# A change to a kernel

A Trainium2 kernel in raw Bass. Each change is traced through the code before it is run; then its result is given, and at the end why.

## The inputs

From the reference program:

~~~python
D_MODEL = 1024
BATCH = 1
SEQ = 256
DEPTH = 2
EPS = 1e-6
GLA_HEADS = 4
GLA_DK = 128
GLA_DV = 256
GLA_GATE_RANK = 16
GLA_GATE_TAU = 16.0
GLA_CHUNK = 64
GLA_PROJ = GLA_HEADS * (2 * GLA_DK + 2 * GLA_DV) + GLA_GATE_RANK
SWA_HEADS = 16
SWA_KV_HEADS = 4
SWA_GROUP = SWA_HEADS // SWA_KV_HEADS
SWA_HEAD_DIM = 64
SWA_WINDOW = 128
SWA_BLOCK = 128
ROT_DIM = SWA_HEAD_DIM // 4
ROPE_THETA = 500000.0
PEER_HEADS = 8
PEER_N_KEYS = 128
PEER_EXPERTS = PEER_N_KEYS * PEER_N_KEYS
PEER_TOPK = 16
PEER_QDIM = 256
PEER_BLOCK = 128
CHUNK = 64
Q_BLOCK = 128
D_FF = 4 * D_MODEL
A_HEADS = 4
A_DQK = 128
A_DV = D_MODEL // A_HEADS
B_HEADS = 8
B_NOPE = 128
B_ROPE = 64
B_VDIM = D_MODEL // B_HEADS
B_QLORA = 384
B_KVLORA = 256
ROPE_THETA_2 = 10000.0
N_A = DEPTH // 2
N_B = DEPTH - N_A
A_PROJ = A_HEADS * (2 * A_DQK + A_DV) + D_MODEL + 2 * A_HEADS
_drawn_inputs = setup_inputs
def setup_inputs(seed=0):
    out = dict(first_inputs(seed))
    for name, value in second_inputs(seed + 1).items():
        if name != "x":
            out[name + "_2"] = value
    return out
def setup_inputs(seed=0):
    import zlib
    import numpy as np
    out = dict(_drawn_inputs(seed))
    spreads = {}
    factors = {'norm_g': 3.314,
     'gla_b_g2': 4.359,
     'gla_norm_g': 7.062,
     'kv_mod_b': 6.407,
     'kv_norm_g': 8.0,
     'swa_sinks': 8.0,
     'mod_b_2': 2.682,
     'norm_g_2': 3.094,
     'a_head_norm_2': 8.0,
     'b_q_norm_2': 8.0,
     'kv_mod_b_2': 8.0,
     'kv_norm_2': 8.0,
     'kv_lora_norm_2': 8.0}
    for name, (base, spread) in spreads.items():
        noise = np.random.default_rng([zlib.crc32(name.encode()), seed]).standard_normal(out[name].shape)
        drawn = base * np.exp(spread * noise) if base else spread * noise
        out[name] = __import__('jax').numpy.asarray(drawn.astype(out[name].dtype))
    for name, factor in factors.items():
        out[name] = (out[name] * factor).astype(out[name].dtype)
    return out
~~~

## The kernel

This version passes the check below. Parts that the changes do not touch are left out, as marked.

~~~python
from contextlib import ExitStack
import numpy as np
import concourse.bass as bass
from concourse import mybir
from concourse.alu_op_type import AluOpType as ALU
ACT = mybir.ActivationFunctionType
AX = mybir.AxisListType.X
F32 = mybir.dt.float32
I32 = mybir.dt.int32
U32 = mybir.dt.uint32
F32R = mybir.dt.float32r
FP16 = mybir.dt.float16
# ... lines 13 to 19 left out
RING = 2
# ... lines 21 to 52 left out
        PLAIN.append((PLAIN[-1] if PLAIN else 0) + (_name not in SPLIT))
TILES = 128
TILE0 = {}
_at = 0
for _name, _n in PLAN:
    if _name in SPLIT:
        TILE0[_name] = _at
        _at += 2 * _n
STRIPS = 28
FIRST_STRIPS = 7
LOOP_STRIPS = 4
MOD1 = [0, 6]
KVMOD1 = 12
MOD2 = [14, 20]
KVMOD2 = 26
SH1, SC1, G1, SH2, SC2, G2 = range(6)
V_STRIPS = [[7, 8, 12, 13], [14, 15, 16, 17]]
SIDE_STRIPS = {"swa": [9, 10, 11], "ml": [18, 19, 21], "ff_0": [20, 26, 27, 22], "mla": [23, 24, 25]}
ORDER = (list(range(FIRST_STRIPS)) + V_STRIPS[0] + SIDE_STRIPS["swa"] + V_STRIPS[1] + SIDE_STRIPS["ml"]
         + SIDE_STRIPS["ff_0"] + SIDE_STRIPS["mla"])
assert sorted(ORDER) == list(range(STRIPS))
PLACE = [ORDER.index(n) for n in range(STRIPS)]
V_FIRST = [PLACE[V_STRIPS[l][0]] for l in range(2)]
SIDE = sum(SIDE_STRIPS.values(), [])
COLS = {}
N_COLS = 0
for _name, _n in [("mod_b", STRIPS * 8), ("norm1", 32), ("kvn1", 8), ("fin", 8),
                  ("norm2", 64), ("kvn2", 8), ("b_g2", 4), ("qn", 3), ("kvl", 2), ("pos", 4)]:
    COLS[_name] = N_COLS
    N_COLS += _n
COLS_POS = COLS["pos"]
N_COLS -= 4
ROWS = {}
N_ROWS = 0
for _name, _n in [("sinks", 16), ("gates_b", 8), ("inv", ROT1 + ROT2), ("gla_norm", DV), ("head_norm", D)]:
    ROWS[_name] = N_ROWS
# ... lines 89 to 96 stand in the diff
TWO_PI_A = 6.28125
TWO_PI_B = float(np.float32(round((TWO_PI - TWO_PI_A) * 2**21) / 2**21))
TWO_PI_C = float(np.float32(TWO_PI - TWO_PI_A - TWO_PI_B))
def build(nc, io, marks):
    new_marks = {}
    with ExitStack() as ctx:
        def sb(name, shape, dt=F32):
            return ctx.enter_context(nc.sbuf_tensor(name, shape, dt))
        def sem(name):
            return ctx.enter_context(nc.semaphore(name))
        with ExitStack() as scope:
            scope.enter_context(nc.sbuf_tensor("mlp_room", [P, MLP_ROOM], F32))
            mlp_hi, mlp_lo = (scope.enter_context(nc.sbuf_tensor(n, [P, DC, SEQ], F32R)) for n in ("mlp_hi", "mlp_lo"))
            hid_hi, hid_lo = (scope.enter_context(nc.sbuf_tensor(n, [P, FF // P, SEQ], F32R)) for n in ("hid_hi", "hid_lo"))
        def over_gate(name, at_):
            with ExitStack() as scope:
                scope.enter_context(nc.sbuf_tensor(f"{name}_room", [P, at_], F32))
                return scope.enter_context(nc.sbuf_tensor(name, [P, DC, SEQ], F32R))
        Y_AT, LAYER_AT, GLA_Y_AT, SWA_OWN_AT, SWA_KV_AT, ML_AT, MLA_Y_AT, GLA_LO_AT = 4096, 6144, 15392, 14336, 26816, 19696, 10880, 29088
        yT_lo = over_gate("yT_lo", Y_AT)
        gla_y, swa_y, ml_y, mla_y = (over_gate(n, at_) for n, at_ in (("gla_y", GLA_Y_AT), ("swa_y", LAYER_AT),
                                                                      ("ml_y", LAYER_AT), ("mla_y", MLA_Y_AT)))
        kv_hi, kv_lo, own_hi = (over_gate(n, at_) for n, at_ in (("kv_hi", SWA_KV_AT), ("kv_lo", LAYER_AT),
                                                                 ("own_hi", SWA_OWN_AT)))
        ml_hi, ml_lo = (over_gate(n, at_) for n, at_ in (("ml_hi", ML_AT), ("ml_lo", ML_AT + DC * SEQ)))
        gla_hi, gla_lo = over_gate("gla_hi", Y_AT), over_gate("gla_lo", GLA_LO_AT)
        gate = sb("gate", [P, KEYS * SEQ])
        ring = sb("ring", [P, RING, SLAB])
        small = sb("small", [P, 4224])
        cols = sb("cols", [P, N_COLS])
        rows = sb("rows", [P, N_ROWS_KEPT])
        subk = sb("subk", [P, 2, 2, KEYS])
        w_gates = sb("w_gates", [P, DC, 8])
        modc = sb("modc", [P, STRIPS, 8])
        strip_part = sb("strip_part", [P, 8])
        scale_c = sb("scale_c", [P, 8])
# ... lines 133 to 139 left out
        after = sb("after", [P, 2 * P])
# ... lines 141 to 148 left out
        u_part = sb("u_part", [P, 2, SEQ])
# ... lines 150 to 188 left out
        slab_landed = [[sem(f"slab_landed{j}_{e}") for e in range(2)] for j in range(RING)]
# ... lines 190 to 206 left out
        u_drained, u_copied, u_added = sem("u_drained"), sem("u_copied"), sem("u_added")
# ... lines 208 to 226 left out
            def wait_ge(self, semaphore, value):
                if self.seen.get(id(semaphore), 0) < value:
                    self.seen[id(semaphore)] = value
                    self.eng.wait_ge(semaphore, value)
# ... lines 231 to 259 left out
        def first_loads_sync(sp):
            sp.dma_start(c_row, io["c_rows"][0].partition_broadcast(P)).then_inc(c_landed, 16)
            sp.dma_start(c2_row, io["c_rows"][1:2]).then_inc(c_landed, 16)
            sp.dma_start(cols[:, :], io["cols"]).then_inc(cols_landed, 16)
            sp.dma_start(x[:, :, :], io["x"]).then_inc(x_landed, 16)
            for c in range(DC):
                if c == DC // 2:
                    sp.dma_start(gla_wgl, io["w_gl"]).then_inc(gla_in_landed, 16)
                    sp.dma_start(gla_wg2[0:16], io["w_g2"]).then_inc(gla_in_landed, 16)
                sp.dma_start(shift_mod[:, c, :], io["mod"][PLACE[MOD1[0] + SH1] * DC + c]).then_inc(shift_landed[c], 16)
# ... lines 270 to 309 left out
        def strip_loads_gpsimd(pool, l):
# ... lines 311 to 313 left out
            pool.wait_ge(u_drained, (l + 1) * 68)
# ... lines 315 to 319 left out
            with pool.Fori(1, LOOP_STRIPS) as i:
# ... lines 321 to 374 left out
        def row_store(v, name, bank, dst=row):
# ... lines 376 to 387 left out
        def stats_scalar(a, name, after, src=None, n=D, parts=NT):
# ... lines 389 to 460 left out
        def turn_tensor(t, name, src, ready, bank=0, chunks=DC):
# ... lines 462 to 474 left out
        def turn_tiles_tensor(t, name, src, ready, bank=0):
# ... lines 476 to 500 left out
        def slab(t, s):
            for e in range(2):
                t.eng.wait_ge(slab_landed[s % RING][e], 16 * (s // RING + 1))
            return ring[:, s % RING, :]
        def gemm_T(t, name, weights, blocks, chunks, src, ready, bank=0, nbanks=4):
            per = min(blocks, 4 if chunks == 3 else SLAB // (chunks * P))
            for b in range(blocks):
                s = START[weights] + b // per
                w = slab(t, s) if b % per == 0 else ring[:, s % RING, :]
# ... lines 510 to 525 left out
        def gemm_M(t, name, weights, chunks, per, width, src, ready, bank=0, last_by_tile=False):
# ... lines 527 to 532 left out
            def product(c, nb, i):
# ... lines 534 to 536 left out
                return nc.tensor.matmul(ps[:, bank + 2 * nb + i, 0:n], src[:, c, i * P:(i + 1) * P],
                                        ring[:, s % RING, at:at + n], start=(c == 0), stop=(c == chunks - 1))
# ... lines 539 to 577 left out
        def tile_gemm_M(t, name, weights, slabs, hi, lo, hi_mark, lo_mark, banks, width=D, last_by_tile=False):
# ... lines 579 to 629 left out
            if not last_by_tile:
                b, n, end = tiles - 1, per - 1, (nbs - 1, NT - 1)
# ... lines 632 to 637 left out
                for nb, i in places:
                    ins = product(b, split_hi, lo, n, nb, i)
                    if (nb, i) != end:
                        full(ins, nb, i)
                ins.then_inc(hi_free, 1)
                full(product(b, split_lo, hi, n, *end), *end)
# ... lines 644 to 660 left out
        def turned_hi_scalar(a, name, dst, bank=0):
# ... lines 662 to 665 left out
        def turned_lo_vector(v, name, dst, hi, bank=0):
# ... lines 667 to 694 left out
        def stat_col(s, kind, i, nb=0):
# ... lines 696 to 743 left out
        def added_vector(v, name, i, nb, returned=0, rstd=None):
# ... lines 745 to 753 left out
        def tile_residual_vector(v, name, norm, s, bank=0, returned=0):
# ... lines 755 to 1247 left out
                    passes(split_hi, "lo", lo).then_inc(hi_free, 1)
                    passes(split_lo, "hi", hi, range(DC - 1, DC)).then_inc(lo_free, 1)
                if b % 2:
                    new_marks[f"{name}.full{b // 2}"] = ("L", 2 + tile + 1)
                    free[bk] = [f"{name}.out{b // 2}"]
        def peer_score_tensor(t, l):
            split_gemm_T(t, f"pq{l}", f"peer_q{l}", 2 * PEER_H, hT_hi, hT_lo)
            for i in range(NT):
                for g in range(2 * PEER_H):
                    bk = 4 + (4 * i + g // 4) % 4
                    if g % 4 == 0:
                        for mark in free[bk]:
                            t.wait_ge(*when(mark))
                        t.wait_ge(*when(f"pq{l}.out{min(7, 2 * (g // 4) + 1)}"))
                    ins = nc.tensor.matmul(ps[:, bk, (g % 4) * KEYS:(g % 4 + 1) * KEYS], peer_qT[:, g, i * P:(i + 1) * P],
                                           subk[:, l, g % 2, :], start=True, stop=True)
                    if g % 4 == 3:
                        ins.then_inc(tensor_steps, t.step(f"sc{l}.full{i}{g // 4}"))
                        free[bk] = [f"sc{l}.out{i}{g // 4}"]
            for b in range(4):
                for mark in free[b]:
                    t.wait_ge(*when(mark))
            first_tile = TILE0[f"u{l}"]
            def u_slab(i, j):
                t.eng.wait_ge(u_drained, i * 8 + (l * 68 + j + 1))
                for e in range(2):
                    tile = first_tile + 2 * j + e
                    out = ps[:, j % 4, e * SEQ:(e + 1) * SEQ]
                    t.eng.wait_ge(hi_made, i * 16 + (tile + 1))
                    for part in (hT_hi, hT_lo):
                        for c in range(DC):
                            nc.tensor.matmul(out, split_hi[:, e, c * P:(c + 1) * P], part[:, c, :],
                                             start=(part is hT_hi and c == 0), stop=False)
                    t.eng.wait_ge(lo_made, i * 16 + (tile + 1))
                    for c in range(DC):
                        ins = nc.tensor.matmul(out, split_lo[:, e, c * P:(c + 1) * P], hT_hi[:, c, :],
                                               start=False, stop=(c == DC - 1))
# ... lines 1285 to 1291 stand in the diff
                tile = first_tile + 2 * j + e
                bank = (2 * j + e) % 4
                t.eng.wait_ge(hi_made, i * 16 + (tile + 1))
                for c in range(DC):
                    nc.tensor.matmul(ps[:, bank, :].rearrange("p (a n) -> p a n", a=2), split_hi[:, e, c * P:(c + 1) * P],
                                     h_parts[:, :, c, :], start=(c == 0), stop=False, skip_group_check=True)
                t.eng.wait_ge(lo_made, i * 16 + (tile + 1))
                for c in range(DC):
                    ins = nc.tensor.matmul(ps[:, bank, SEQ:2 * SEQ], split_lo[:, e, c * P:(c + 1) * P], hT_hi[:, c, :],
                                           start=False, stop=(c == DC - 1), skip_group_check=True)
# ... lines 1302 to 1316 stand in the diff
        def split_hi_scalar(a, name, i, j, e, per=4):
            tile = TILE0[name] + 2 * j + e
            s = START[name] + j
            slot = s % RING
            if name in ("v0", "v1"):
                a.eng.wait_ge(lo_free, i * (2 * per) + (tile + 1))
                nc.scalar.activation(gate_hi[:, e, :], at(gate, i, 2 * per * SEQ, (2 * j + e) * SEQ, SEQ), ACT.Copy)
            a.eng.wait_ge(slab_landed[slot][e], i * (8 * per) + 16 * (s // RING + 1))
            a.eng.wait_ge(hi_free, i * (2 * per) + (tile + 1))
            nc.scalar.activation(split_hi[:, e, :], ring[:, slot, e * D:(e + 1) * D], ACT.Copy).then_inc(hi_made, 1)
        def split_lo_gpsimd(g, name, slabs):
            for j in range(slabs):
                for e in range(2):
                    tile = TILE0[name] + 2 * j + e
                    g.wait_ge(lo_made, tile)
                    g.wait_ge(hi_made, tile + 1)
                    g.wait_ge(lo_free, tile + 1)
                    nc.gpsimd.tensor_tensor(split_lo[:, e, :], ring[:, (START[name] + j) % RING, e * D:(e + 1) * D],
                                            split_hi[:, e, :].bitcast(F32), ALU.subtract).then_inc(lo_made, 1)
        def routes_gpsimd(g, l):
            g.eng.wait_ge(routes_cleared[l], 16 * CLEARS)
            routes = io["routes"][l].rearrange("a p t -> (a p t)").unsqueeze(1)
            for b in range(BATCHES):
                g.wait_ge(*when(f"weights{l}.{b}"))
                for hh in range(PER):
                    g.wait_ge(routes_added, 16 * TOPK * ((l * BATCHES + b) * PER + hh))
                    for k in range(TOPK):
                        n = hh * TOPK + k
                        g.eng.indirect_dma_start(
                            out=routes,
                            out_offset=bass.IndirectOffsetOnAxis(ap=r_index[:, b, n:n + 1].bitcast(U32), axis=0),
                            in_=r_weight[:, b, n:n + 1], in_offset=None, compute_op=ALU.add) \
                            .then_inc(routes_added, 16)
            g.wait_ge(routes_added, 16 * HK * (l + 1))
            g.wait_ge(*when(f"sel{l}.turned"))
            for slab in range(ROUTE_RING):
                g.eng.dma_start(route_in[slab], routes_of(l, slab)).then_inc(first_routes_landed, 16)
# ... lines 1354 to 1357 left out
        def split_lo_vector(v, name, i, j, e):
# ... lines 1359 to 1364 left out
            nc.vector.tensor_tensor(split_lo[:, e, :], ring[:, (START[name] + j) % RING, e * D:(e + 1) * D],
                                    split_hi[:, e, :].bitcast(F32), ALU.subtract).then_inc(lo_made, 1)
        def peer_score_scalar(a, l):
            tile_norm_scalar(a, f"n2_{l}", ("gla_out", "swa_out")[l],
                             lambda: split_hi_scalar(a, f"peer_q{l}", 0, 0, 0))
            a.wait_ge(x_kept, 64 * (l + 1))
            for c in range(DC):
                chunk_scalar(a, f"n2_{l}", hT_hi, c, 4, scale_c, MOD1[l] + SH2, f"pq{l}.hi{c}")
            split_hi_scalar(a, f"peer_q{l}", 0, 0, 1)
            for g in range(8):
                for e in range(2):
                    if g < 7:
                        split_hi_scalar(a, f"peer_q{l}", 0, g + 1, e)
                a.wait_ge(*when(f"pq{l}.full{g}"))
                nc.scalar.activation(peer_qT[:, 2 * g:2 * g + 2, :].rearrange("p a b -> p (a b)"),
                                     ps[:, g % 4, :], ACT.Copy).then_inc(scalar_steps, a.step(f"pq{l}.out{g}"))
            for j in range(4):
                nc.scalar.activation(stat[:, 60 + j:61 + j], zeros[:, 0:1], ACT.Copy).then_inc(u_drained, 1)
            for i in range(NT):
                if i:
                    for e in range(2):
                        split_hi_scalar(a, f"u{l}", 0, 0, e, 8)
                    if l:
                        a.wait_ge(*when(f"side{SIDE.index(MOD1[1] + G2) * DC + DC - 1}"))
                    else:
                        a.eng.wait_ge(first_mod_used, FIRST_CHUNKS + (FIRST_STRIPS - 2) * DC)
                for g in range(4):
                    a.wait_ge(*when(f"sc{l}.full{i}{g}"))
                    nc.scalar.activation(scores[:, i, 4 * g:4 * g + 4, :].rearrange("p a b -> p (a b)"),
                                         ps[:, 4 + g, :], ACT.Copy).then_inc(scalar_steps, a.step(f"sc{l}.out{i}{g}"))
            def drain(i, j):
                a.eng.wait_ge(lo_free, i * 16 + (TILE0[f"u{l}"] + 2 * j + 4))
                nc.scalar.activation(at(gate, i, 16 * SEQ, 2 * j * SEQ, 2 * SEQ), ps[:, j % 4, :], ACT.Gelu) \
                    .then_inc(u_drained, 1)
            def late_copy(i, j):
                a.eng.wait_ge(lo_free, i * 16 + (TILE0[f"u{l}"] + 2 * j + 4))
                a.eng.wait_ge(u_drained, i * 8 + (l * 68 + j + 4))
# ... lines 1402 to 1408 stand in the diff
                a.wait_ge(*when(f"chosen{l}.{b}"))
                w = r_weight[:, b, :] if b < BATCHES else e_sel[:, 2, :]
                nc.scalar.activation(w, w, ACT.Exp) \
                    .then_inc(scalar_steps, a.step(f"weights{l}.exp{b}"))
            for s in range(64):
                i, j = s // 8, s % 8
                if s:
                    for e in range(2):
# ... lines 1417 to 1429 stand in the diff
            slot = START[f"v{l}"] % RING
            def first_hi(e):
                a.eng.wait_ge(slab_landed[slot][e], 16 * (START[f"v{l}"] // RING + 1))
                a.eng.wait_ge(hi_free, first_tile + e + 1)
                nc.scalar.activation(split_hi[:, e, :], ring[:, slot, e * D:(e + 1) * D], ACT.Copy).then_inc(hi_made, 1)
            first_hi(0)
            a.eng.wait_ge(banks_free, (2 * l + 1) * GROUPS + 2)
            a.wait_ge(routes_merged, 64 * l + 1)
            route_load_scalar(a, l, ROUTE_RING)
            a.eng.wait_ge(hi_free, first_tile + 2)
            for e in range(2):
                nc.scalar.activation(gate_hi[:, e, :], gate[:, e * SEQ:(e + 1) * SEQ], ACT.Copy) \
                    .then_inc(scalar_steps, a.step(f"v{l}.gate_hi{e}"))
            late_copy(7, 7)
            first_hi(1)
            late_gelu(7, 7)
            a.seen.clear()
        def top16(v, src, left, vals, idx):
            nc.vector.max(vals[:, 0:8], src).then_inc(vector_steps, v.step())
            v.wait_ge(vector_steps, v.n)
            nc.vector.max_index(idx[:, 0:8], vals[:, 0:8], src).then_inc(vector_steps, v.step())
            nc.vector.match_replace(left, vals[:, 0:8], src, -3.0e38).then_inc(vector_steps, v.step())
            v.wait_ge(vector_steps, v.n)
            nc.vector.max(vals[:, 8:16], left).then_inc(vector_steps, v.step())
            v.wait_ge(vector_steps, v.n)
            nc.vector.max_index(idx[:, 8:16], vals[:, 8:16], left).then_inc(vector_steps, v.step())
        def peer_choose_vector(v, l):
            tile_norm_vector(v, f"n2_{l}")
            if l:
                side_strip_made(v, MOD1[1] + SC2)
            else:
                first_strip_made(v, SC2)
            scale_vector(v, f"n2_{l}", scale_c, col("norm1", 2 * l + 1), MOD1[l] + SC2)
            v.wait_ge(vector_steps, v.n)
            less_splits_vector(v, f"peer_q{l}", 0, 1)
            for b in range(DC // 2):
# ... lines 1466 to 1483 left out
            paced.through(EXP_AT[BATCHES] + 1)
            assert paced.weighed == BATCHES
            weights_vector(v, l, BATCHES, e_sel[:, 2, :], PEER_H)
            paced.through(TURN_AT + 1)
            selected_vector(v, l, paced)
            paced.through(ROUTES_FROM)
            for slab in range(ROUTES_FROM, 64):
                group = 2 * l * GROUPS + slab - ROUTES_FROM
                routes_group_vector(v, group)
                paced.through(slab + 1)
                if slab == ROUTES_FROM + 1:
                    v.eng.wait_ge(u_drained, l * 68 + 4 + 32)
                if slab > ROUTES_FROM:
# ... lines 1497 to 1532 left out
            nc.vector.tensor_tensor(pairs(hot_c[r]), of_key(0, KEYS), of_token(1, KEYS),
                                    ALU.is_equal).then_inc(hot_cols, 1)
            v.eng.wait_ge(hot_equal, n + 1)
            for m in reversed(range(W_PARTS)):
                ins = nc.vector.tensor_tensor(pairs(hot_r[r][m]), equal, of_token(2 + m, HALF), ALU.mult)
            ins.then_inc(hot_rows, 1)
        def hot_merge_vector(v, n):
            odd, g = n // GROUPS % 2, n % GROUPS
            v.eng.wait_ge(routes_full, n + 1)
            dst = gate[:, :].rearrange("p (n t) -> p n t", t=SEQ)[:, odd * HALF:(odd + 1) * HALF,
                                                                 P + GROUP * g:P + GROUP * (g + 1)]
            nc.vector.scalar_tensor_tensor(out=dst, in0=ps[:, 5 + n % 2, :].rearrange("p (t n) -> p n t", t=GROUP),
                                           scalar=1.0 / W_SCALE, in1=dst, op0=ALU.mult, op1=ALU.mult) \
                .then_inc(banks_free, 1)
        def routes_group_tensor(t, n):
            t.eng.wait_ge(hot_rows, n + 1)
            t.eng.wait_ge(hot_cols, n + 1)
            t.eng.wait_ge(banks_free, n + 1)
            for k in range(GROUP):
                for m in range(W_PARTS):
                    ins = nc.tensor.matmul(ps[:, 5 + n % 2, k * HALF:(k + 1) * HALF], hot_c[n % 2][:, k, :],
                                           hot_r[n % 2][m][:, k, :], start=(m == 0), stop=(m == W_PARTS - 1))
            ins.then_inc(routes_full, 1)
        def peer_turn_tensor(t, l):
            t.wait_ge(*when(f"weights{l}.{BATCHES}"))
            for mark in free[4]:
                t.wait_ge(*when(mark))
            for part in range(3):
                ins = nc.tensor.transpose(ps[:, 4, part * P:(part + 1) * P], e_sel[:, part, :], ident[:, :])
            ins.then_inc(tensor_steps, t.step(f"sel{l}.turned"))
            free[4] = [f"selT{l}"]
        class UTiles:
            def __init__(self, v, l):
                self.v, self.l, self.tile, self.spent, self.weighed = v, l, 2 * POOL_SLABS, 0.0, 0
            def one(self):
                v, l, (slab, e) = self.v, self.l, divmod(self.tile, 2)
# ... lines 1569 to 1576 stand in the diff
                    self.weighed += 1
# ... lines 1578 to 1584 stand in the diff
                    self.spent -= share
            def through(self, slab):
                while self.tile < 2 * slab:
                    self.one()
            def chosen(self, b):
                assert self.tile <= max(2 * EXP_AT[b], 2 * POOL_SLABS), (b, self.tile)
        def choose_batch_vector(v, l, i, b, paced):
            w = r_weight[:, b, :] if i == 0 else e_sel[:, 2, b * ROWS_B:(b + 1) * ROWS_B]
            v.wait_ge(*when(f"sc{l}.out{i}{b}"))
            for q in range(2 * PER):
                top16(v, scores[:, i, 2 * PER * b + q, :], cand2, top_v[:, q, :], top_i[:, q, :])
                paced.after(1.57)
            v.wait_ge(vector_steps, v.n)
            nc.vector.tensor_copy(top_if, top_i).then_inc(vector_steps, v.step())
            sides = top_v.rearrange("p (h q) k -> p h q k", q=2)
            half = TOPK // 2
            nc.vector.tensor_tensor(
                cand.rearrange("p h (a b) -> p h a b", b=TOPK),
                sides[:, :, 0, 0:half].unsqueeze(3).to_broadcast([P, PER, half, TOPK]),
                sides[:, :, 1, :].unsqueeze(2).to_broadcast([P, PER, half, TOPK]), ALU.add) \
                .then_inc(vector_steps, v.step())
            v.wait_ge(vector_steps, v.n)
            nc.vector.tensor_tensor(cand[:, :, CELLS - half:], sides[:, :, 0, half:],
                                    sides[:, :, 1, 0:1].to_broadcast([P, PER, half]), ALU.add) \
                .then_inc(vector_steps, v.step())
            paced.after(0.8)
            for hh in range(PER):
                n = hh * TOPK
                v.wait_ge(vector_steps, v.n)
                top16(v, cand[:, hh, :], cand2, w[:, n:n + TOPK], c_i[:, n:n + TOPK])
                paced.after(1.57)
            if i == 0:
                less_than_best_vector(v, l, b, w, PER, paced)
            v.wait_ge(vector_steps, v.n)
            nc.vector.tensor_copy(c_cell, c_i).then_inc(vector_steps, v.step())
            for part, (op, bits, scalar, op0, op1) in enumerate((
# ... lines 1621 to 1651 left out
            v.wait_ge(vector_steps, v.n)
            nc.vector.scalar_tensor_tensor(out=c_pf, in0=e_part[:, 0, :], scalar=float(KEYS), in1=e_part[:, 1, :],
                                           op0=ALU.mult, op1=ALU.add).then_inc(vector_steps, v.step())
            v.wait_ge(vector_steps, v.n)
            nc.vector.tensor_scalar(r_index[:, b, :], c_pf, float(P), token[:, 0:1], ALU.mult, ALU.add) \
                .then_inc(vector_steps, v.step())
        def less_than_best_vector(v, l, b, w, heads, paced):
            w = w.rearrange("p (h k) -> p h k", k=TOPK)
            big = stat[:, 0:heads]
            v.wait_ge(vector_steps, v.n)
            nc.vector.tensor_copy(big.unsqueeze(2), w[:, :, 0:1]).then_inc(vector_steps, v.step())
            v.wait_ge(vector_steps, v.n)
            nc.vector.tensor_tensor(w, w, big.unsqueeze(2).to_broadcast([P, heads, TOPK]), ALU.subtract) \
                .then_inc(vector_steps, v.step(f"chosen{l}.{b}"))
            paced.chosen(b)
            paced.after(0.4)
        def weights_vector(v, l, b, w, heads):
            w = w.rearrange("p (h k) -> p h k", k=TOPK)
            big, part = stat[:, 0:heads], stat[:, 16:16 + heads]
            v.wait_ge(*when(f"weights{l}.exp{b}"))
            nc.vector.tensor_reduce(big, w, AX, ALU.add).then_inc(vector_steps, v.step())
            v.wait_ge(vector_steps, v.n)
            nc.vector.reciprocal(part, big).then_inc(vector_steps, v.step())
            v.wait_ge(vector_steps, v.n)
            nc.vector.tensor_tensor(w, w, part.unsqueeze(2).to_broadcast([P, heads, TOPK]), ALU.mult) \
                .then_inc(vector_steps, v.step(f"weights{l}.{b}"))
        def at(ap2d, i, step, off, n):
            if isinstance(i, int):
                return ap2d[:, i * step + off:i * step + off + n]
            return ap2d[:, bass.ds(i * step + off, n)]
        def routes_merge_vector(v, l, slab):
            if slab < ROUTE_RING:
                v.wait_ge(first_routes_landed, 16 * ROUTE_RING * (l + 1))
            else:
                v.wait_ge(route_landed[slab % ROUTE_RING], 16 * (15 * l + slab // ROUTE_RING))
            v.wait_ge(u_drained, 68 * l + 4 + slab + 1)
# ... lines 1688 to 1697 stand in the diff
            def less(e):
                v.eng.wait_ge(hi_made, first_tile + e + 1)
                v.eng.wait_ge(lo_free, first_tile + e + 1)
                nc.vector.tensor_tensor(split_lo[:, e, :], ring[:, slot, e * D:(e + 1) * D],
                                        split_hi[:, e, :].bitcast(F32), ALU.subtract).then_inc(lo_made, 1)
            less(0)
            for e in range(2):
# ... lines 1705 to 1711 stand in the diff
            for k in STRIP_CHUNKS[j]:
                strip_chunk_vector(v, l, i - 4, k)
            if j == 7:
                strip_store_vector(v, l, i - 4)
        def peer_routes_vector(v, l):
            groups = (2 * l + 1) * GROUPS
            routes_merge_vector(v, l, 0)
            first_slab_vector(v, l)
            routes_group_vector(v, groups)
            routes_merge_vector(v, l, 1)
            for slab in range(1, 64):
                if slab < 63:
                    routes_merge_vector(v, l, slab + 1)
                if slab < 32 and slab % 2 == 0:
                    routes_group_vector(v, groups + slab // 2)
                for e in range(2):
                    split_lo_vector(v, f"v{l}", slab // 8, slab % 8, e)
                if slab < 32 and slab % 2:
                    if slab == 1:
                        v.eng.wait_ge(u_drained, (l + 1) * 68)
                    hot_merge_vector(v, groups + slab // 2)
                if slab >= 32:
                    strip_part_vector(v, l, slab // 8, slab % 8)
                if slab == 31:
                    v.eng.wait_ge(lo_free, TILE0[f"v{l}"] + 2 + LAYER // SEQ)
                    if l == 0:
                        first_strip_made(v, G2)
                    row_from_col(v, f"g2_{l}", modc[:, PLACE[MOD1[l] + G2], :], 5, "V")
                if slab == 57:
                    row_store(v, f"g2_{l}", 5)
                if l and slab == 58:
                    row_from_col(v, "fin", col("fin"), 5, "V")
                if l and slab == 61:
                    row_store(v, "fin", 5, fin_row)
            v.seen.clear()
        def peer_out_tensor(t, l):
            first_tile = TILE0[f"v{l}"]
            def first_slab():
                for e in range(2):
                    t.eng.wait_ge(hi_made, first_tile + e + 1)
# ... lines 1752 to 1758 stand in the diff
                            if w is split_lo:
                                t.eng.wait_ge(lo_made, first_tile + e + 1)
                            for n in range(NT):
                                ins = product(e, w, g, n, nb, e == 0 and (w, g) == (split_hi, gate_hi))
                                if nb and g is gate_lo and n == NT - 1:
                                    ins.then_inc(hi_free, 1)
                    ins.then_inc(lo_free, 1)
            def body(i):
                for j in range(8):
                    if isinstance(i, int) and i == j == 0:
                        first_slab()
                        continue
                    if isinstance(i, int) and i < 4 and j % 2:
                        routes_group_tensor(t, (2 * l + 1) * GROUPS + 4 * i + j // 2)
                    if l and isinstance(i, int) and (i, j) == (7, 4):
                        row_from_col(t, "fin", None, 5, "T")
                    if isinstance(i, int) and i == j == 7:
                        last_slab()
                        continue
                    for e in range(2):
                        tile = first_tile + 2 * j + e
                        t.eng.wait_ge(hi_made, i * 16 + (tile + 1))
                        for w, g in ((split_hi, gate_hi), (split_hi, gate_lo), (split_lo, gate_hi)):
                            if g is gate_lo:
                                t.eng.wait_ge(gate_lo_made, i * 16 + (TILES * l + 2 * j + e + 1))
                            if w is split_lo:
                                t.eng.wait_ge(lo_made, i * 16 + (tile + 1))
                            for n in range(NT):
                                for nb in range(2):
                                    ins = product(e, w, g, n, nb)
                                    if n == 0 and nb == 0 and w is split_lo:
                                        ins.then_inc(hi_free, 1)
                        ins.then_inc(lo_free, 1)
            def product(e, w, g, n, nb, opens=False):
                return nc.tensor.matmul(ps[:, 2 * nb + n, :], g[:, e, n * P:(n + 1) * P],
                                        w[:, e, nb * BANK:(nb + 1) * BANK],
# ... lines 1795 to 1820 left out
            with t.eng.Fori(4, 7) as i:
# ... lines 1822 to 1867 left out
        def copy_scalar(a, name, dsts, bank, func=ACT.Copy, width=BANK):
# ... lines 1869 to 2416 left out
        def mlp_tensor(t, l):
# ... lines 2418 to 2459 left out
            with t.eng.Fori(1, MLP_STEPS) as i:
# ... lines 2461 to 2520 left out
        def mlp_scalar(a, l, after_):
# ... lines 2522 to 2554 left out
            with a.eng.Fori(2, MLP_STEPS) as i:
# ... lines 2556 to 2562 left out
            with a.eng.Fori(1, MLP_STEPS) as i:
# ... lines 2564 to 2568 left out
        def mlp_vector(v, l):
# ... lines 2570 to 2588 left out
            def less(i, j, e):
# ... lines 2590 to 2592 left out
                nc.vector.tensor_tensor(split_lo[:, e, :], ring[:, (START[f"ffn1_{l}"] + j) % RING, e * D:(e + 1) * D],
# ... lines 2594 to 2612 left out
            else:
                with v.eng.Fori(1, MLP_STEPS) as i:
# ... lines 2615 to 2776 left out
        def _(sp):
            first_loads_sync(sp)
            cleared = [io["routes"][l].rearrange("a p t -> (a p t)").rearrange("(q p n m) -> q p n m", q=CLEARS, p=P, m=2 * SEQ)
                       for l in range(2)]
            no_routes = u_part[:, :, :].rearrange("p a n -> p (a n)").unsqueeze(1).to_broadcast([P, 4, 2 * SEQ])
            def clear_routes(l, q):
                dst = cleared[l][q] if isinstance(q, int) else \
                    cleared[l][bass.ds(q, 1)].rearrange("q p n m -> (q p) n m")
                sp.dma_start(dst, no_routes).then_inc(routes_cleared[l], 16)
            spans = []
            for name, n in PLAN:
                tiles = TILE0.get(name)
                if spans and tiles is None and spans[-1][2] is None:
                    spans[-1] = (spans[-1][0], START[name] + n, None)
                else:
                    spans.append((START[name], START[name] + n, tiles))
            def used_up(a, tiles, n, e):
                if tiles is None:
                    return slab_used, n + (PLAIN[a])
                return lo_made, n * 2 + (tiles + e + 1)
            halves = [slice(e * D, (e + 1) * D) for e in range(2)]
            for k, (a, end, tiles) in enumerate(spans):
                for s in (a, a + 1):
                    for e in range(2):
                        if k:
                            before, _, tiles_before = spans[k - 1]
                            sp.wait_ge(*used_up(before, tiles_before, s - RING - before, e))
                        sp.dma_start(ring[:, s % RING, halves[e]], io["stream"][s, :, halves[e]]) \
                            .then_inc(slab_landed[s % RING][e], 16)
                    if a in FIRST_CLEARS:
                        if not FIRST_CLEARS.index(a) and s == a:
                            sp.wait_ge(*when("constants"))
                        clear_routes(0, 2 * FIRST_CLEARS.index(a) + s - a)
                    if a == START["peer_q0"]:
                        clear_routes(0, 6 + s - a)
                if a == START["qa"]:
                    sp.wait_ge(*when("f2_0.full3"))
                    sp.dma_start(qb_rope_w, io["qb_rope"][:, :]).then_inc(qb_rope_landed, 16)
                if end - a > 4:
                    def pair(i):
                        for j in range(RING):
                            for e in range(2):
                                sp.wait_ge(*used_up(a, tiles, i * RING + (j - RING), e))
                                sp.dma_start(ring[:, (a + j) % RING, halves[e]],
                                             io["stream"][bass.ds(i * RING + (a + j), 1), :, halves[e]]
                                             .rearrange("a p n -> (a p) n")) \
                                    .then_inc(slab_landed[(a + j) % RING][e], 16)
                    if a == START["u0"]:
                        with sp.Fori(1, 1 + CLEARS) as i:
                            pair(i)
                            clear_routes(1, i - 1)
                        with sp.Fori(1 + CLEARS, (end - a) // RING) as i:
                            pair(i)
                    else:
                        with sp.Fori(1, (end - a) // RING) as i:
                            pair(i)
                for s in range(a + ((end - a) // RING * RING if end - a > 4 else RING), end):
                    for e in range(2):
                        sp.wait_ge(*used_up(a, tiles, s - RING - a, e))
                        sp.dma_start(ring[:, s % RING, halves[e]], io["stream"][s, :, halves[e]]) \
                            .then_inc(slab_landed[s % RING][e], 16)
            for i in range(NT):
                for nb in range(2):
                    sp.wait_ge(*when(f"f2_1.x{i}{nb}"))
                    sp.dma_start(io["out"][:, i, half(nb)], x[:, i, half(nb)]).then_inc(out_written, 16)
            sp.wait_ge(out_written, 64)
        @block.gpsimd
        def _(pool):
            g = Steps(pool, "G")
            constants_gpsimd(g)
            for free_at_first in (hi_free, lo_free, banks_free, u_added):
                pool.sem_inc(free_at_first, 2)
            pool.sem_inc(strip_stored, 1)
            pool.wait_ge(x_landed, 16)
            scale_loads(pool, DC // 2, DC)
            c_kept_gpsimd(g)
            pool.wait_ge(first_mod_used, FIRST_CHUNKS - 4)
            inputs_gpsimd(pool)
            first_mod_loads(pool, 2, FIRST_STRIPS - 1)
            for l in range(2):
                for i in range(NT):
                    for nb in range(2):
                        g.wait_ge(*when(f"{('gla_out', 'swa_out')[l]}.x{i}{nb}"))
                        pool.dma_start(io["x_kept"][:, i, half(nb)], x[:, i, half(nb)]).then_inc(x_kept, 16)
                if l:
                    side_loads_gpsimd(g, "swa", 2)
                else:
                    first_mod_loads(pool, FIRST_STRIPS - 1, FIRST_STRIPS)
                split_lo_gpsimd(g, f"u{l}", POOL_SLABS)
                routes_gpsimd(g, l)
                strip_loads_gpsimd(pool, l)
                pool.wait_ge(lo_free, TILE0[f"v{l}"] + 2 + (LAYER + NT * D) // SEQ)
# ... lines 2869 to 3010 left out
~~~

## The check

Each version is built for the chip and then run in the instruction-level simulator with its race detector on. The run must end, and the outputs must be finite and agree with the reference within bounds. A version can fail by a data race, a semaphore race, a deadlock, NaN or inf, wrong values, a read of memory that it has not written, or a refusal by the build. The simulator fills memory that was never written with NaN and refuses most reads of bytes that still belong to an earlier tile.

## Change 1, to the kernel above

~~~diff
--- before.py
+++ after.py
@@ -89,8 +89,10 @@
     N_ROWS += _n
 N_ROWS_KEPT = ROWS["gla_norm"]
 POOL_SLABS, HEAD_START = 6, 23.0
-EXP_AT = [5, 8, 14, 20, 42]
-TURN_AT, ROUTES_FROM = 44, 48
+EXP_AT = [5, 8, 14, 20, 44]
+TURN_AT, ROUTES_FROM = 46, 48
+PAIRED_FROM = 16
+PAIRED = 64 - PAIRED_FROM
 CLEARS = 8
 FIRST_CLEARS = [START["gla_v"], START["gla_og"], START["gla_out"]]
 TWO_PI = 6.283185307179586
@@ -1285,7 +1287,7 @@
                         if c == 0:
                             ins.then_inc(hi_free, 1)
                     ins.then_inc(lo_free, 1)
-            with t.eng.Fori(0, 4) as i:
+            with t.eng.Fori(0, PAIRED_FROM // 8) as i:
                 for j in range(8):
                     u_slab(i, j)
             def paired_tile(i, j, e):
@@ -1302,15 +1304,15 @@
                     if c == 0:
                         ins.then_inc(hi_free, 1)
                 ins.then_inc(lo_free, 1)
-            t.eng.wait_ge(u_drained, l * 68 + 34)
-            for slab in range(32, 64):
+            t.eng.wait_ge(u_drained, l * 68 + PAIRED_FROM + 2)
+            for slab in range(PAIRED_FROM, 64):
                 if slab == TURN_AT:
                     peer_turn_tensor(t, l)
                 if slab >= ROUTES_FROM:
                     routes_group_tensor(t, 2 * l * GROUPS + slab - ROUTES_FROM)
-                t.eng.wait_ge(u_added, l * 32 + slab - 31)
-                if slab == 33:
-                    t.eng.wait_ge(u_drained, l * 68 + 36)
+                t.eng.wait_ge(u_added, l * PAIRED + slab - PAIRED_FROM + 1)
+                if slab == PAIRED_FROM + 1:
+                    t.eng.wait_ge(u_drained, l * 68 + PAIRED_FROM + 4)
                 for e in range(2):
                     paired_tile(slab // 8, slab % 8, e)
             t.seen.clear()
@@ -1402,7 +1404,7 @@
                 bank = 2 * (j % 2)
                 nc.scalar.activation(u_part[:, :, :], ps[:, bank:bank + 2, 0:SEQ], ACT.Copy).then_inc(u_copied, 1)
             def late_gelu(i, j):
-                a.eng.wait_ge(u_added, i * 8 + (l * 32 + j - 29))
+                a.eng.wait_ge(u_added, i * 8 + (l * PAIRED + j - PAIRED_FROM + 3))
                 nc.scalar.activation(at(gate, i, 16 * SEQ, 2 * j * SEQ, 2 * SEQ),
                                      u_part[:, :, :].rearrange("p a n -> p (a n)"), ACT.Gelu).then_inc(u_drained, 1)
             def weights_exp(b):
@@ -1417,13 +1419,13 @@
                         split_hi_scalar(a, f"u{l}", i, j, e, 8)
                 if s in EXP_AT:
                     weights_exp(EXP_AT.index(s))
-                if 0 < s <= 32:
+                if 0 < s <= PAIRED_FROM:
                     drain((s - 1) // 8, (s - 1) % 8)
                 if s == 33 and l == 0:
                     a.eng.wait_ge(routes_cleared[1], 16 * CLEARS)
-                if s >= 34:
+                if s >= PAIRED_FROM + 2:
                     late_gelu((s - 2) // 8, (s - 2) % 8)
-                if s >= 33:
+                if s >= PAIRED_FROM + 1:
                     late_copy((s - 1) // 8, (s - 1) % 8)
             late_gelu(7, 6)
             first_tile = TILE0[f"v{l}"]
@@ -1569,8 +1571,8 @@
                 if self.tile == 2 * POOL_SLABS:
                     v.wait_ge(lo_made, TILE0[f"u{l}"] + 2 * POOL_SLABS)
                 split_lo_vector(v, f"u{l}", slab // 8, slab % 8, e)
-                if e and slab > 32:
-                    u_sum_vector(v, l, (slab - 33) // 8, (slab - 33) % 8)
+                if e and slab > PAIRED_FROM:
+                    u_sum_vector(v, l, slab - PAIRED_FROM - 1)
                 self.tile += 1
                 if self.weighed < BATCHES and self.tile == 2 * EXP_AT[self.weighed] + 3:
                     weights_vector(v, l, self.weighed, r_weight[:, self.weighed, :], PER)
@@ -1578,7 +1580,7 @@
             def after(self, us):
                 self.spent += us
                 while self.spent > 0:
-                    share = HEAD_START if self.tile == 2 * POOL_SLABS else 1.55 if self.tile < 64 else 1.2
+                    share = HEAD_START if self.tile == 2 * POOL_SLABS else 1.55 if self.tile < 2 * PAIRED_FROM else 1.2
                     if self.tile == 2 * POOL_SLABS and self.spent < share:
                         return
                     self.one()
@@ -1688,10 +1690,10 @@
             dst = gate[:, 2 * slab * SEQ:(2 * slab + 2) * SEQ].rearrange("p (a t) -> p a t", t=SEQ)[:, :, 0:P]
             nc.vector.tensor_tensor(dst, dst, route_in[slab % ROUTE_RING], ALU.mult) \
                 .then_inc(routes_merged, 1)
-        def u_sum_vector(v, l, i, j):
-            v.eng.wait_ge(u_copied, i * 8 + (l * 32 + j + 1))
+        def u_sum_vector(v, l, n):
+            v.eng.wait_ge(u_copied, l * PAIRED + n + 1)
             u = u_part[:, :, :]
-            bank = 2 * (j % 2)
+            bank = 2 * (n % 2)
             nc.vector.tensor_tensor(u, u, ps[:, bank:bank + 2, SEQ:2 * SEQ], ALU.add).then_inc(u_added, 1)
         def first_slab_vector(v, l):
             first_tile, slot = TILE0[f"v{l}"], START[f"v{l}"] % RING
@@ -1705,7 +1707,7 @@
                 v.wait_ge(*when(f"v{l}.gate_hi{e}"))
                 nc.vector.tensor_tensor(gate_lo[:, e, :], gate[:, e * SEQ:(e + 1) * SEQ],
                                         gate_hi[:, e, :].bitcast(F32), ALU.subtract).then_inc(gate_lo_made, 1)
-            u_sum_vector(v, l, 3, 7)
+            u_sum_vector(v, l, PAIRED - 1)
             less(1)
         STRIP_CHUNKS = [[0], [1], [2], [3, 4], [5], [6], [7], []]
         def strip_part_vector(v, l, i, j):
@@ -1752,7 +1754,7 @@
                     t.wait_ge(*when(f"v{l}.gate_hi{e}"))
                     for nb in range(2):
                         if e == 0:
-                            t.eng.wait_ge(u_added, (l + 1) * 32 + 1 + nb)
+                            t.eng.wait_ge(u_added, (l + 1) * PAIRED + 1 + nb)
                         for w, g in ((split_hi, gate_hi), (split_hi, gate_lo), (split_lo, gate_hi)):
                             if g is gate_lo:
                                 t.eng.wait_ge(gate_lo_made, TILES * l + e + 1)
~~~

### Trace

1. Hunks in the diff's order.
- Constants: `EXP_AT` last entry 42→44, `TURN_AT` 44→46, new `PAIRED_FROM = 16`, `PAIRED = 48`. The paired form of the u product now starts at slab 16 instead of 32.
- Tensor loop: `Fori(0, PAIRED_FROM // 8)` runs 2 trips, not 4; PSUM banks 0–3.
- Tensor paired loop: starts at 16; waits on `u_drained` and `u_added` are re-based.
- `late_gelu`: the `u_added` threshold is re-based.
- Scalar loop: `drain` for s ≤ 16, `late_copy` from s = 17, `late_gelu` from s = 18. The context line `if s == 33 and l == 0` is unchanged.
- `UTiles.one`: `u_sum_vector` from slab 17, with a flat index.
- `after`: the pacing threshold.
- `u_sum_vector(v, l, n)`: `u_copied` wait and bank from n.
- `first_slab_vector`: last sum is `PAIRED - 1`.
- `peer_out_tensor`: the `u_added` end counts.

2. Do the unpaired slabs hand banks 0–3 to the paired ones safely? Unpaired slab q uses bank q%4, so slabs 12, 13, 14, 15 use 0, 1, 2, 3. `u_drained` gets 4 primers and then one per drained slab. Before slab 16 the wait is `l * 68 + 18`, that is drains 0..13, and slab 16 writes banks 0 and 1 by `(2 * j + e) % 4`. Before slab 17 the wait is `l * 68 + 20`, drains 0..15, and it writes banks 2 and 3. The hand-over is closed by those two waits.

3. Paired bank reuse through `u_added`. It starts at 2 (`sem_inc(free_at_first, 2)`). Slab 16 asks 1 and slab 17 asks 2, both met. Slab 18 asks 3, the sum of slab 16, whose banks 0 and 1 it takes. Middle: slab 40 asks 25, which is 23 sums, slabs 16..38; it reuses the banks of slab 38. Last: slab 63 asks 48, 46 sums, through slab 61. Layer 1 adds 48 throughout, equal to the 48 sums per layer. `first_slab` on Tensor asks 49 and 50 in layer 0: sums through slab 62 (banks 0, 1) and slab 63 (banks 2, 3). All agree.

4. Scalar and Vector counts. `late_gelu` of slab q waits 8i + j − 13 = q − 13: slab 16 asks 3, the first sum; slab 63 asks 50, the last. `late_copy` of slab q waits `u_drained` ≥ q + 4: slab 16 asks 20, which drains 0..15 give; slab 17 asks 21, which `late_gelu` of slab 16 gives earlier in trip s = 18. `u_sum_vector` of n waits `u_copied` ≥ 48l + n + 1. Slab 17 calls n = 0, slab 63 calls n = 46, and `first_slab_vector` calls n = 47. Bank 2·(n%2) equals 2·(j%2), since 16 is even. Nothing is off by one.

5. Can the new sums deadlock against the choose work? At s = 20 Scalar waits `chosen{l}.3`. Vector must have marked it with `self.tile <= 2 * EXP_AT[b]` = 40, so at most slab 19 and the sum of slab 18, which needs `late_copy` at s = 19, before s = 20. For b = 4 the limit is 88 tiles: slab 43, sum of slab 42, `late_copy` at s = 43, before s = 44. `peer_turn_tensor` before slab 46 waits `weights{l}.{BATCHES}`; Vector reaches it after `through(EXP_AT[BATCHES] + 1)` = through(45), which needs the sum of slab 43, already multiplied. No cycle appears. Whether the pacing keeps `assert self.tile <= ...` true depends on unprinted lines, so that part stays open.

6. The unchanged `u_drained` wait in `peer_choose_vector` at slab `ROUTES_FROM + 1` asks `l * 68 + 4 + 32`. It guards `hot_merge_vector` on keys 0..63 of `gate`, which are slabs 0..31. It concerns the gate, not the pairing point, so 32 is right there.

7. Who else touches `u_part`? It is now written from s = 17. On the SP queue `no_routes = u_part[...]...to_broadcast(...)` is the zero source of every clear of the routes in DRAM. For layer 1's routes the clears are issued during the u0 stream: `with sp.Fori(1, 1 + CLEARS) as i: pair(i); clear_routes(1, i - 1)`, eight DMAs that read `u_part`. What keeps Scalar from overwriting it first? The line is `if s == 33 and l == 0: a.eng.wait_ge(routes_cleared[1], 16 * CLEARS)`. In the old code it stood just before the first `late_copy`, at s = 33. It still says 33, while the first `late_copy` is now at s = 17.

8. Is there another order between the clears and that copy? SP by hand: i = 1 loads slabs 2 and 3, then clear 0; i = 8 waits `lo_made` for slabs 14 and 15, loads 16 and 17, then issues clear 7. The next load, slab 18, comes after it. Scalar at s = 17: `split_hi_scalar` of slab 17 waits `slab_landed` for slab 17; `drain` is skipped (17 > 16); `late_copy(2, 0)` waits `lo_free` for slab 16 and `u_drained` ≥ 20, then writes `u_part[:, :, :]`. The latest SP work that this proves is slab 17's load landing. Clear 7 is issued after that load, so it may not even have begun.

9. Could queue order cover the earlier clears? The Trainium skill's DMA page says two DMAs through one engine are not ordered in completion, and that only the full completion semaphore shows a DMA done. Even granting a queue order, clear 7 lies behind slab 17's load. `late_copy` has no wait on `routes_cleared[1]`; Scalar's wait for it comes 16 trips later, and GpSimd's wait on `routes_cleared[1]` belongs to layer 1's `routes_gpsimd`. So a DMA read and a Scalar write of the same SBUF bytes are unordered.

10. Effect beyond the race: clear 7 may write u sums instead of zeros into layer 1's routes, to which weights are then added by `compute_op=ALU.add`, giving finite wrong values. That depends on timing. The missing order holds on every schedule.

11. Remaining places. Operands keep their shapes and engines: `u_sum_vector` still takes one PSUM and one SBUF input, and the copy and Gelu are as before. No memory is added. Layer 1 has no clears left reading `u_part`.

12. Weighing: bank hand-overs and counts close; the guard left at s = 33 does not. The forecast is a data race on `u_part` in layer 0, between SP's clears of `routes[1]`, certainly the last one, and `late_copy` at s = 17. Wrong values rank below it, as only possible.

Verdict before the run: it fails with a data race (chance of passing: 4 in 100).

### Result

The version failed with a data race.

~~~text
RaceCondition: Single-core race (core 0)
WRITE(u_part) without proper synchronization with prior op READ(u_part) that updates routes_cleared1 to 128, but this WRITE only waited on routes_cleared1 >= 112. The prior op is SDMA packets on HWDGE queue of SP (qSPDynamicHW) engines 0,1,2,3,4,5,6,7,8,9,10,11,12,13,14,15 (#113 on engine 0).
Prior Instruction I-261 :  SP DMACopy out=[dt.float32@routes1_set:R[SP_tmp_259][[512, 512], [1, 1], [1, 512]], R64[SP_bcreg1_lo:SP_bcreg1_hi]] in=[dt.float32@u_part_set:[[512, 128], [0, 4], [1, 512]], R64[SP_bcreg1_lo:SP_bcreg1_hi]] queue=qSPDynamicHW mode=Copy oob_is_err=True cce_op=AluOpType.bypass single_packet=False ant_dge_precooked=False  update:S[routes_cleared1]+=16
Current Instruction I-2926 : ACT Activation wait:S[u_drained]>=20 out=[dt.float32@u_part_set:[[512, 128], [1, 512]]] in=[dt.float32@ps_set:[[4096, 128], [512, 2], [1, 256]], 0, 1, 0] func=ActivationFunctionType.Copy  update:S[u_copied]++1
~~~

## Trying a fix

Steps 7 to 9 found this: I-2926 is `late_copy(2, 0)`, I-261 the clear in SP's loop. Landed slab 17 vouches for seven clears, 112; the eighth makes 128. The guard left at `s == 33` must stand before the first copy, at `PAIRED_FROM + 1`.

~~~diff
--- before.py
+++ after.py
@@ -1422,5 +1422,5 @@
                 if 0 < s <= PAIRED_FROM:
                     drain((s - 1) // 8, (s - 1) % 8)
-                if s == 33 and l == 0:
+                if s == PAIRED_FROM + 1 and l == 0:
                     a.eng.wait_ge(routes_cleared[1], 16 * CLEARS)
                 if s >= PAIRED_FROM + 2:
~~~

Scalar now waits for all 128 before its first write of `u_part`. The new risk is a deadlock, but clear 7 needs only `lo_made` of slabs 14 and 15, whose splits precede any paired sum, and Scalar has already split slab 17 when it waits. The bank and sum counts close as traced. A second fault in left-out lines that this race hid stays possible, but a pass is much likelier. Chance of passing: 90 in 100.

The patched version passed the check.

The pass confirms that waiting for the eighth clear removes the race, that no deadlock follows and that no second fault shows; the patched version was not run on a chip. The patch cures the fault and keeps the earlier pairing. Issuing `clear_routes(1, i - 1)` before `pair(i)` would likely serve too, by ring order; untried.

## Why change 1 failed

A write over the source of a DMA has to come after that DMA's read. By the skill's DMA page, only the full completion count shows that a DMA is done. Before the change the guard's trip number was also that of the first copy, so it supplied this order.

Results on a chip could be wrong: the late clear could copy u values into `routes[1]`, to which weights are then added.

The trace in hindsight. Steps 7 to 9 decided it. Step 9 left open whether queue order covers the earlier clears. It does for their reads: within one ring a later packet's write comes after an earlier packet's read, so slab 17's landed load covers the clears queued ahead of it.

Step 5 left the pacing assertion open because lines are left out; the version built and ran, so it held. Step 6's keys 0..63 rest on `HALF`, which is not printed. Steps 2 to 5, on counts and bank hand-overs, fit the patched version passing with those lines unchanged. The wrong values of step 10 were not seen in a run; they could follow from the same missing order, depending on timing.

To carry over. When a change moves the first write of a buffer to an earlier loop trip, look for guards tied to the old trip number, and list every DMA that still reads the buffer as a source, with what puts the write after its read, such as a wait on its full completion count, or on that of a later DMA queued behind it on the same rings.
